# A change to a kernel

A Trainium2 kernel in raw Bass. Each change is traced through the code before it is run; then its result is given, and at the end why.

## The inputs

From the reference program:

~~~python
D_MODEL = 2048
BATCH = 1
SEQ = 256
DEPTH = 2
D_MIX = D_MODEL
GROUP = D_MIX // 4
MLA_HEADS = 4
MLA_NOPE = 128
MLA_ROPE = 64
MLA_V = GROUP // MLA_HEADS
MLA_QK = MLA_NOPE + MLA_ROPE
Q_LORA = 512
KV_LORA = 256
ROPE_BASE = 10000.0
ATT_BLOCK = 128
SC_WIDTH = GROUP
SC_K = 3
CF_WIDTH = GROUP
CF_K = 31
RET_HEADS = 4
RET_DV = GROUP // RET_HEADS
RET_DK = RET_DV // 2
RET_CHUNK = 128
D_FF = 5632
FFN_K = 3
PLE_DIM = 256
EPS = 1e-6
IN_SIZES = (Q_LORA, KV_LORA, MLA_ROPE,
            SC_WIDTH, SC_WIDTH, SC_WIDTH,
            CF_WIDTH, CF_WIDTH,
            RET_HEADS * RET_DK, RET_HEADS * RET_DK,
            RET_HEADS * RET_DV, RET_HEADS * RET_DV)
N_IN = sum(IN_SIZES)
F32 = jnp.float32
D_MIX_2 = D_MODEL
N_GROUPS = 4
GROUP_W = D_MIX_2 // N_GROUPS
HEAD_DIM = 128
N_HEADS = GROUP_W // HEAD_DIM
DIFF_QK_DIM = HEAD_DIM // 2
MOBA_BLOCK = 256
MOBA_TOPK = 3
MOBA_Q_CHUNK = 64
GLA_DK = HEAD_DIM // 2
GLA_DV = HEAD_DIM
GLA_RANK = 16
GLA_TAU = 16.0
Q_BLOCK = 128
def setup_inputs(seed=0):
    out = dict(first_inputs(seed))
    for name, value in second_inputs(seed + 1).items():
        if name != "x":
            out[name + "_2"] = value
    return out
def setup_inputs(seed=0):
    import zlib
    import numpy as np
    out = dict(_drawn_inputs(seed))
    spreads = {}
    factors = {'g_qa': 8.0,
     'g_kva': 8.0,
     'g_qn': 8.0,
     'g_kn': 8.0,
     'g_cf_ln': 5.729,
     'b_cf_ln': 6.252,
     'g_ret': 6.941,
     'g_ffn': 2.857,
     'g_pe': 8.0,
     'norm_g_2': 4.63,
     'fox_fb_2': 64.0,
     'diff_lam_2': 6.033,
     'diff_norm_g_2': 8.0,
     'gla_ba_2': 5.877,
     'gla_norm_g_2': 8.0,
     'final_norm_g_2': 7.635}
    for name, (base, spread) in spreads.items():
        noise = np.random.default_rng([zlib.crc32(name.encode()), seed]).standard_normal(out[name].shape)
        drawn = base * np.exp(spread * noise) if base else spread * noise
        out[name] = jnp.asarray(drawn.astype(out[name].dtype))
    for name, factor in factors.items():
        out[name] = (out[name] * factor).astype(out[name].dtype)
    return out
~~~

## The kernel

This version passes the check below. Parts that the changes do not touch are left out, as marked.

~~~python
from contextlib import ExitStack
import numpy as np
import concourse.bass as bass
from concourse import mybir
F32 = mybir.dt.float32
F32R = mybir.dt.float32r
I32 = mybir.dt.int32
ALU = mybir.AluOpType
ACT = mybir.ActivationFunctionType
AX = mybir.AxisListType.X
P = 128
T = 256
D = 2048
DC = D // P
L = 2
F = 5632
FC = F // P
NG = 4
GC = FC // NG
HEADS = 4
DVE_CF, POOL_CF = (0, 1), (2, 3)
EPS = 1e-6
RAW = 4
PI = float(np.pi)
LEVELS = (128, 64, 32, 16, 8, 4, 2, 1)
FINE = (16, 8, 4, 2, 1, 0)
A_ZQ, A_ZKV, A_ZKR, A_SCB, A_SCC, A_SCH, A_CFA, A_CFG, A_RQ, A_RK, A_RV, A_RG = (
    0, 512, 768, 832, 1344, 1856, 2368, 2880, 3392, 3648, 3904, 4416)
B_FQ, B_FF, B_FG, B_DQ, B_MQ, B_GQ, B_GA, B_GG = 0, 1536, 1540, 2052, 4100, 6148, 7172, 7188
def rotation(half, group):
    m = np.zeros((P, P), np.float32)
    for base in range(0, P, group):
        for i in range(half):
            m[base + half + i, base + i] = -1.0
            m[base + i, base + half + i] = 1.0
    return m
def rope_rows(rot, group):
    inv = (np.float32(500000.0) ** (-np.arange(0, rot, 2, dtype=np.float32) / np.float32(rot))).astype(np.float32)
    ang = (np.arange(T, dtype=np.float32)[:, None] * inv[None, :]).astype(np.float32)
    cos, sin = np.ones((P, T), np.float32), np.zeros((P, T), np.float32)
    for base in range(0, P, group):
        for i in range(rot):
            cos[base + i] = np.cos(ang[:, i % (rot // 2)].astype(np.float64))
            sin[base + i] = np.sin(ang[:, i % (rot // 2)].astype(np.float64))
    return cos, sin
# ... lines 46 to 69 left out
CONST = constant_blocks()
CONST_AT, CONST_W = {}, 0
# ... lines 72 to 74 left out
TABLES = np.concatenate(rope_rows(16, 64) + rope_rows(32, 128), 1)
for _k, _n in enumerate(("cos_diff", "sin_diff", "cos_moba", "sin_moba")):
    CONST_AT[_n] = (CONST_AT["decay0"][0] + _k * T, T)
VECTORS = (("g_mix", 16), ("g_qa", 4), ("g_kva", 2), ("g_qn", 2), ("g_kn", 2), ("w_sc", 12), ("w_cf", 124),
# ... lines 79 to 81 left out
class Run:
    def __init__(self, name, w, kt, m, count, col, src, k0=0, loop=False):
        self.name, self.w, self.kt, self.m, self.count, self.col = name, w, kt, m, count, col
        self.src, self.k0, self.loop, self.first = src, k0, loop, 0
def build(nc, d, out):
    with ExitStack() as ctx:
        _build(nc, d, out, ctx)
    return nc
def _build(nc, d, out, ctx):
    def sb(name, shape, dt=F32):
        return ctx.enter_context(nc.sbuf_tensor(name, shape, dt))
    x = sb("x", [P, DC, T])
    H = sb("H", [P, DC, 2 * T], F32R)
    raw = sb("raw", [P, RAW, 2048])
    whi = sb("whi", [P, 2, 2048], F32R)
    wlo = sb("wlo", [P, 2, 2048], F32R)
# ... lines 98 to 108 left out
    rms = sb("rms", [P, T])
    act_f = sqtmp
    rstd = sb("rstd", [P, 2 * T])
    tmp = sb("tmp", [P, 4, T])
# ... lines 113 to 121 left out
    area = nc.sbuf_tensor("z", [P, 32, T], F32)
    z = area.__enter__()
    area_y = nc.sbuf_tensor("y", [P, DC, T], F32)
    y = area_y.__enter__()
    area_y.__exit__(None, None, None)
    area_cq = nc.sbuf_tensor("cq", [P, 6, 2 * T], F32R)
# ... lines 128 to 130 left out
    G = ctx.enter_context(nc.sbuf_tensor("G", [P, 2, GC, 2 * T], F32R))
    ctx.enter_context(nc.sbuf_tensor("rest_of_y", [P, 48 * T - 2 * GC * 2 * T], F32))
    bank = [ctx.enter_context(nc.psum_tensor(f"bank{b}", [P, 512], F32)) for b in range(4)]
    pS = ctx.enter_context(nc.psum_tensor("pS", [P, 512], F32))
    pT = ctx.enter_context(nc.psum_tensor("pT", [P, 512], F32))
    pO = ctx.enter_context(nc.psum_tensor("pO", [P, 512], F32))
    pX = ctx.enter_context(nc.psum_tensor("pX", [P, 512], F32))
    aux = [pS, pT, pO, pX]
    sems = {}
    def S(name):
        if name not in sems:
            sems[name] = ctx.enter_context(nc.semaphore(name))
        return sems[name]
    def C(name, a=0, b=None):
        at, w = CONST_AT[name]
        return cst[:, at + a:at + (w if b is None else b)]
# ... lines 147 to 153 left out
    def col(name, l, k=0):
        at = col_at[name, l] + k
        return cols[:, at:at + 1]
# ... lines 157 to 175 left out
    def straight(c0, step=P):
        return lambda i, j: c0 + (i * 4 + j) * step
    runs, by = [], {}
    def add(key, *a, **k):
        r = Run(key, *a, **k)
        r.first = sum(q.count for q in runs)
        runs.append(r)
        by[key] = r
# ... lines 184 to 195 left out
        up, down = d["w_up"][l], d["w_down"][l]
# ... lines 197 to 215 left out
    def run_of(n):
        for r in runs:
            if r.first <= n < r.first + r.count:
                return r
        return None
    def groups(eng, r, tail):
        full = (r.count - tail) // 4 if r.loop else 0
        if full >= 2:
            with eng.Fori(0, full) as i:
                for j in range(4):
                    yield i, j
        else:
            full = 0
        for k in range(4 * full, r.count):
            yield k // 4, k % 4
    def at_run(r, i, j, ahead=0):
        return run_of(r.first + 4 * i + j + ahead) if isinstance(i, int) else r
    Y_ORDER = [[12, 13, 14, 15, 4, 5, 6, 7, 0, 1, 2, 3, 8, 9, 10, 11],
               [12, 13, 14, 15, 0, 1, 2, 3, 4, 5, 6, 7, 8, 9, 10, 11]]
    def zd(k):
        return z[:, (28 + k) % 32, :]
    def decay_at(v):
        return small2[:] if v % 2 == 0 else tmp[:, 2, :]
    def advance(beside, stages=2):
        for _ in range(stages if beside is not None else 0):
            next(beside, None)
    def finish(beside):
        for _ in beside:
            pass
    block = ctx.enter_context(nc.Block())
    @block.sync
    def _(sp):
        xs = d["x"][0].rearrange("(b t) f -> t b f", t=P)
        sp.dma_start(z[:, 0:16, :].rearrange("p (b c) t -> p b (c t)", b=2), xs).then_inc(S("x_in"), 16)
        for r in runs:
            for i, j in groups(sp, r, 0):
# ... lines 252 to 256 left out
                sp.dma_start(raw[:, slot, 0:r.kt * r.m].rearrange("p (k m) -> p k m", m=r.m),
                             src).then_inc(S(f"raw{slot}"), 16)
        sp.wait_ge(S("out_stored"), 16 * 8)
    @block.gpsimd
    def _(pool):
# ... lines 262 to 267 left out
        def square_sum(final):
# ... lines 269 to 273 left out
            if done["tap"]:
                pool.wait_ge(S("cf_pool"), done["tap"])
            for c in range(DC):
                pool.wait_ge(*final(c))
# ... lines 278 to 290 left out
        def slab_of(key):
            return lambda c: (S("evac"), by[key].first + c + 1)
        def activations(l, g):
# ... lines 294 to 296 left out
            for i, j in groups(pool, r, 2):
                if j % 2 == 0:
                    continue
                pair = 2 * i + j // 2
                pool.wait_ge(S("evac"), r.first + 4 * i + j + 1)
                pool.wait_ge(S("gate_silu"), 1 + base + pair + 1)
                pool.wait_ge(S("g_ready"), 1 + base + pair)
                pool.tensor_tensor(act_f[:], tmp[:, 3, :], tmp[:, 2, :], ALU.mult).then_inc(S("act_f32"), 1)
                pool.wait_ge(S("g_hi"), base + pair + 1)
                gg = G[:, g % 2, bass.ds(pair, 1), :].rearrange("p a t -> p (a t)")
# ... lines 307 to 309 left out
        for l in range(L):
            pool.wait_ge(S("head_out"), 8 * l + HEADS)
            pool.wait_ge(S("square_sum"), done["norm"])
            for c in POOL_CF:
                pool.wait_ge(S("evac"), by["cfa", l].first + c + 1)
                u, o = z[:, 28 + c, :], z[:, 16 + c, :]
                for s in range(31):
                    if done["tap"]:
                        pool.wait_ge(S("cf_pool"), done["tap"])
                    done["tap"] += 1
                    w = col("w_cf", l, (30 - s) * 4 + c).to_broadcast([P, T - s])
                    pool.tensor_tensor(sqtmp[:, s:T], u[:, 0:T - s], w, ALU.mult).then_inc(S("cf_product"), 1)
                    pool.wait_ge(S("cf_product"), done["tap"])
                    before = o[:, s:T] if s else col("b_cf", l, c).to_broadcast([P, T])
                    pool.tensor_tensor(o[:, s:T], before, sqtmp[:, s:T], ALU.add).then_inc(S("cf_pool"), 1)
# ... lines 325 to 339 left out
                    e = decay_at(v)
                    pool.tensor_tensor(w4[:, 2 * (v % 2), :], z[:, 2 + c, :], e, ALU.mult)
                    pool.tensor_tensor(w4[:, 2 * (v % 2) + 1, :], z[:, c, :], e, ALU.mult).then_inc(S("level_ready"), 1)
            square_sum(slab_of(("wout", l)))
    @block.tensor
    def _(pe):
        cnt = {}
        def nth(name):
            cnt[name] = cnt.get(name, 0) + 1
            return cnt[name]
        def run(key, operand=None, beside=None):
            r = by[key]
            for i, j in groups(pe, r, 0):
                n = r.first + j
                pe.wait_ge(S("lo_ready"), n + 4 * i + 1)
                if not (isinstance(i, int) and n + 4 * i < 4):
                    pe.wait_ge(S("evac"), n + 4 * i - 3)
                b = bank[n % 4]
                for k in range(r.kt):
                    if k == r.kt * 6 // 8:
                        advance(beside, 1)
                    if operand is not None and (isinstance(i, int) and i == 0 and j == 0 or r.loop and j == 0):
                        operand(k)
                    w = slice(k * r.m, (k + 1) * r.m)
                    o = b[0:r.m, 0:T]
                    pe.matmul(o, whi[:, n % 2, w], r.src[:, k, 0:T], start=k == 0, stop=False)
                    pe.matmul(o, whi[:, n % 2, w], r.src[:, k, T:2 * T], start=False, stop=False)
                    last = pe.matmul(o, wlo[:, n % 2, w], r.src[:, k, 0:T], start=False, stop=k == r.kt - 1)
                last.then_inc(S("slab_done"), 1)
                advance(beside, 1)
        def transposed(pieces):
            for rnd in range(0, len(pieces), 4):
                k = nth("setup_round")
                if k > 4:
                    pe.wait_ge(S("x_chunk"), k - 4)
                for q, piece in enumerate(pieces[rnd:rnd + 4]):
                    last = pe.transpose(aux[(k - 1) % 4][:, q * P:(q + 1) * P], piece, C("ident"))
                last.then_inc(S("setup_turn"), 1)
        def norm_sum():
            k = nth("norm")
            pe.wait_ge(S("square_sum"), k)
            pe.matmul(pX[:, 0:T], ones[:], sqacc[:], start=True, stop=True).then_inc(S("norm_sum"), 1)
        def norm_beside():
            yield
            norm_sum()
            yield
        def h_ready(base):
            return lambda c: pe.wait_ge(S("h_ready"), base + c + 1)
        def y_ready(base, block_):
            return lambda c: pe.wait_ge(S("h_ready"), base + Y_ORDER[block_].index(c) + 1)
        def sum_features(src, chunks, dst, wait, rows_=P):
            pe.wait_ge(*wait)
            for c in range(chunks):
                last = pe.matmul(dst, ones[0:rows_, :], src(c), start=c == 0, stop=c == chunks - 1)
            last.then_inc(S("feature_sum"), 1)
        def token_sums(srcs):
            for s, parts in enumerate(srcs):
                for t in range(2):
                    for m, (src, n) in enumerate(parts):
                        last = pe.matmul(pX[:, 2 * s + t:2 * s + t + 1], src[0:n, t * P:(t + 1) * P], ones[0:n, 0:1],
                                         start=m == 0, stop=m == len(parts) - 1, skip_group_check=True)
            last.then_inc(S("feature_sum"), 1)
        def spread(n):
            pe.wait_ge(S("inverted"), nth("spread"))
            for c in range(n):
                last = pe.matmul(pX[:, c * P:(c + 1) * P], inv_rms[:, c:c + 1].to_broadcast([P, P]), C("ident"),
                                 start=True, stop=True, skip_group_check=True)
            last.then_inc(S("spread"), 1)
        def head_sum():
            pe.wait_ge(S("head_sq"), nth("head_sq"))
            token_sums([[(small2, P)]])
        def scores(pairs, wait):
            k = nth("scores")
            pe.wait_ge(*wait)
            if k > 1:
                pe.wait_ge(S("masked"), k - 1)
            for a, b, q0, w in ((0, P, 0, P), (P, 3 * P, P, T)):
                for m, (q, kk) in enumerate(pairs):
                    last = pe.matmul(pS[:, a:b], q[:, q0:q0 + P], kk[:, 0:w], start=m == 0, stop=m == len(pairs) - 1)
            last.then_inc(S("scores"), 1)
        def turn_probs(unit):
            k = nth("turn")
            pe.wait_ge(S("probs"), k)
            for b in range(3):
                last = pe.transpose(pT[:, b * P:(b + 1) * P], soft[:, unit, b * P:(b + 1) * P], C("ident"))
            last.then_inc(S("probs_turned"), 1)
        def turn_v(v):
            k = nth("turn_v")
            if k > 1:
                pe.wait_ge(S("head_out"), k - 1)
            for b in range(2):
                last = pe.transpose(pO[:, T + b * P:T + (b + 1) * P], v[:, b * P:(b + 1) * P], C("ident"))
            last.then_inc(S("v_turned"), 1)
        def prob_v():
            k = nth("pv")
            pe.wait_ge(S("probT"), k)
            pe.wait_ge(S("vtok"), k)
            pe.matmul(pO[:, 0:T], vtok[:, 0:P], probT[:, 0:T], start=True, stop=False)
            pe.matmul(pO[:, P:T], vtok[:, P:T], probT[:, T:384], start=False, stop=True).then_inc(S("head_pv"), 1)
        def rotate(mats, wait):
            pe.wait_ge(*wait)
            for o, (lhs, src) in enumerate(mats):
                last = pe.matmul(pX[0:lhs.shape[1], o * T:(o + 1) * T], lhs, src, start=o == 0, stop=True,
                                 skip_group_check=True)
            last.then_inc(S("rotated"), 1)
        def free_rotate(lhs, src):
            k = nth("rope")
            if k > 1:
                pe.wait_ge(S("rope_done"), k - 1)
            pe.matmul(pX[:, 0:T], lhs, src, start=True, stop=True).then_inc(S("rotated"), 1)
        def heads(qkv, fox=None):
            def first(h):
                q, kk, _ = qkv[h]
                if fox is None:
                    scores([(q, kk)], (S("rope_done"), cnt["ropes"]))
                else:
                    fox_scores(h, q, kk, fox)
# ... lines 457 to 467 left out
        def fox_scores(h, q, kk, l):
            k = nth("scores")
            pe.wait_ge(S("fox_cum"), l + 1)
            if k > 1:
                pe.wait_ge(S("masked"), k - 1)
            pick = C("ident")[0:HEADS, h:h + 1].to_broadcast([HEADS, T])
            for a, b, q0, w in ((0, P, 0, P), (P, 3 * P, P, T)):
                pe.matmul(pS[:, a:b], q[:, q0:q0 + P], kk[:, 0:w], start=True, stop=False)
                pe.matmul(pS[:, a:b], w4[0:HEADS, 0, q0:q0 + P], pick[:, 0:w], start=False, stop=False)
                last = pe.matmul(pS[:, a:b], pick[:, q0:q0 + P], w4[0:HEADS, 1, 0:w], start=False, stop=True)
            last.then_inc(S("scores"), 1)
        def ret_heads(l):
            yield
            yield
            pe.wait_ge(S("evac"), by["ret", l].first + 4)
            for h in range(2):
                for s in range(2):
# ... lines 485 to 514 left out
            def sums():
                pe.wait_ge(S("mla_sq"), nth("mla"))
                token_sums([[(w4[:, 2 * m, :], P), (w4[:, 2 * m + 1, :], 64)] for m in range(2)])
# ... lines 518 to 539 left out
        def ropes(lhs, key, chunk):
            pe.wait_ge(S("head_out"), cnt["pv"])
            for c in range(8):
                pe.wait_ge(S("evac"), by[key].first + c + 1)
                free_rotate(lhs, z[:, (chunk + c) % 32, :])
                yield
            cnt["ropes"] = cnt["rope"]
        def gla_heads(l):
            yield
            yield
            for c in range(2):
                pe.wait_ge(S("evac"), by["glaa", l].first + 1)
                pe.wait_ge(S("tables_in"), 32)
                last = pe.matmul(pX[:, c * T:(c + 1) * T], wa2[:, l, c * P:(c + 1) * P], small[0:16, :],
# ... lines 554 to 596 left out
        def fox_heads(l):
            yield
            yield
            yield
            yield
            yield from heads([(z[:, 12 + h, :], z[:, 16 + h, :], z[:, 20 + h, :]) for h in range(HEADS)], l)
            yield from ropes(C("rot_diff"), ("diff", l), 28)
# ... lines 604 to 606 left out
            def first(h, s):
                q, kk = zd(h)[64 * s:64 * s + 64], zd(4 + h)[64 * s:64 * s + 64]
                scores([(q, kk)], (S("rope_done"), cnt["ropes"]))
# ... lines 610 to 635 left out
        zc = z[:, 16:20, :].rearrange("p a t -> p (a t)")
# ... lines 637 to 702 left out
    def _(act):
        cnt = {}
        def nth(name):
            cnt[name] = cnt.get(name, 0) + 1
            return cnt[name]
        def link(ins):
            k = nth("link")
            ins.then_inc(S("act_order"), 1)
            act.wait_ge(S("act_order"), k)
        def split_hi(r, i, j, ahead):
            rr = at_run(r, i, j, ahead)
            if rr is None:
                return
            n = r.first + j + ahead
            w = rr.kt * rr.m
            act.wait_ge(S(f"raw{n % RAW}"), 16 * (n // RAW + 1 + i))
            act.activation(whi[:, n % 2, 0:w], raw[:, n % RAW, 0:w], ACT.Copy).then_inc(S("hi_ready"), 1)
        def run(key, beside=None):
            r = by[key]
            for i, j in groups(act, r, 2):
                act.wait_ge(S("slab_done"), r.first + j + 4 * i + 1)
                split_hi(r, i, j, 2)
                yield i, j
                advance(beside)
        def root(dst, src, mean):
            act.activation(dst, src, ACT.Sqrt, scale=mean, bias=eps[:]).then_inc(S("root"), 1)
        def norm():
            act.wait_ge(S("norm_sum"), nth("norm"))
            act.activation(rms[:], pX[:, 0:T], ACT.Sqrt, scale=1.0 / D, bias=eps[:]).then_inc(S("rms"), 1)
        def h_hi(src, name, base):
            for c in range(DC):
                if name:
                    act.wait_ge(S(name), base + c + 1)
                act.activation(H[:, c, 0:T], src(c), ACT.Copy).then_inc(S("h_hi"), 1)
        def y_hi(block_, lo, hi):
            for c in Y_ORDER[block_][lo:hi]:
                act.activation(H[:, c, 0:T], y[:, c, :], ACT.Copy).then_inc(S("h_hi"), 1)
        def norm_h():
            k = nth("norm_h")
            norm()
            h_hi(lambda c: tmp[:, c % 4, :], "h_f32", DC * (k - 1))
        def x_hi(g, l, name, base):
            for c in range(DC):
                act.wait_ge(S(name), base + (c // 2 + 1 if name == "x_chunk" else c + 1))
                act.activation(H[:, c, 0:T], x[:, c, :], ACT.Copy, scale=col(g, l, c)).then_inc(S("h_hi"), 1)
        def exp_rows(unit):
            k = nth("exp")
            act.wait_ge(S("row_max"), k)
            for b, (lo, hi) in enumerate(((0, P), (P, 384))):
                last = act.activation(soft[:, unit, lo:hi], soft[:, unit, lo:hi], ACT.Exp,
                                      bias=stat[:, 4 * unit + b:4 * unit + b + 1],
                                      accum_out=stat[:, 4 * unit + 2 + b:4 * unit + 3 + b])
            last.then_inc(S("exp"), 1)
        def take_probs():
            k = nth("take")
            act.wait_ge(S("probs_turned"), k)
            if cnt["v"] > 1:
                act.wait_ge(S("head_pv"), cnt["v"] - 1)
            act.activation(probT[:], pT[:, 0:384], ACT.Copy).then_inc(S("probT"), 1)
        def take_v():
            k = nth("v")
            act.wait_ge(S("v_turned"), k)
            if k > 1:
                act.wait_ge(S("head_pv"), k - 1)
            act.activation(vtok[:], pO[:, T:2 * T], ACT.Copy).then_inc(S("vtok"), 1)
        def square_head():
            act.wait_ge(S("head_pv"), cnt["v"])
            act.activation(small2[:], pO[:, 0:T], ACT.Square).then_inc(S("head_sq"), 1)
        def root_head():
            act.wait_ge(S("feature_sum"), nth("fs"))
            root(rstd[:, 0:T], pX[:, 0:T], 1.0 / P)
        def root_tokens(columns, mean):
            act.wait_ge(S("feature_sum"), nth("fs"))
            if "spread" in cnt:
                act.wait_ge(S("spread"), cnt["spread"])
            nth("spread")
            root(inv_rms[:, 0:columns], pX[:, 0:columns], mean)
        def heads():
            exp_rows(0)
            yield
            for h in range(HEADS):
                take_v()
                if h + 1 < HEADS:
                    exp_rows((h + 1) % 2)
                yield
                take_probs()
                yield
                yield
        def gates(key, chunk, first=0, beside=None):
            for i, j in run(key, beside):
                k = 4 * i + j
                if k >= first:
                    act.wait_ge(S("evac"), by[key].first + k + 1)
                    act.activation(z[:, (chunk + k) % 32, :], z[:, (chunk + k) % 32, :],
                                   ACT.Silu).then_inc(S("gate"), 1)
        def ret_heads(l):
# ... lines 799 to 810 left out
            yield
            act.wait_ge(S("evac"), by["zkr", l].first + 1)
            act.activation(w4[:], z[:, 0:4, :], ACT.Square).then_inc(S("lora_sq"), 1)
            yield
# ... lines 815 to 825 left out
        def mla_heads(l):
            def squares(h):
                if h:
                    act.wait_ge(S("mla_rope"), cnt["mla"])
                act.activation(w4[:, 0, :], z[:, h, :], ACT.Square)
                act.activation(w4[0:64, 1, :], z[0:64, 4 + h, :], ACT.Square)
                act.activation(w4[:, 2, :], z[:, 8 + 2 * h, :], ACT.Square)
                act.activation(w4[0:64, 3, :], small[0:64, :], ACT.Square).then_inc(S("mla_sq"), 1)
            act.wait_ge(S("evac"), by["kv", l].first + 8)
            squares(0)
            yield
# ... lines 837 to 888 left out
        def fox_heads(l):
            act.wait_ge(S("fox_x"), l + 1)
            f = w4[0:HEADS, :, :]
            link(act.activation(f[:, 2, :], small2[0:HEADS, :], ACT.Abs))
            link(act.activation(f[:, 2, :], f[:, 2, :], ACT.Exp, scale=-1.0))
            act.activation(f[:, 2, :], f[:, 2, :], ACT.Ln, bias=1.0).then_inc(S("fox_ln"), 1)
            yield
            yield
            yield from heads()
# ... lines 898 to 916 left out
        zc = z[:, 16:20, :].rearrange("p a t -> p (a t)")
        for part, tile, v, w in vector_loads():
            act.dma_start(zc[part:part + v.shape[0], tile * P:tile * P + w], v).then_inc(S("vec_in"), 16)
        act.dma_start(z[:, 20:24, :].rearrange("p (l b) f -> p l b f", l=L)[:, 0],
                      d["p"][0, 0].rearrange("(b t) f -> t b f", t=P)).then_inc(S("p_in"), 16)
# ... lines 922 to 940 left out
        for l in range(L):
            gates(("ret", l), 16, 8)
            beside = ret_heads(l)
            for key in ("zq", "zkr", "cfg", "cfa"):
                for i, j in run((key, l), beside):
                    if key == "cfg":
                        act.wait_ge(S("evac"), by["cfg", l].first + 4 * i + j + 1)
                        act.activation(z[:, 8 + 4 * i + j, :], z[:, 8 + 4 * i + j, :],
                                       ACT.Sigmoid).then_inc(S("cf_gate"), 1)
# ... lines 950 to 959 left out
            act.activation(z[:, 20:24, :], z[:, 16:20, :], ACT.Square).then_inc(S("cf_sq"), 1)
            act.wait_ge(S("evac"), by["sc", l].first + 12)
            act.wait_ge(S("head_out"), 8 * (l + 1))
            y_hi(0, 0, 12)
# ... lines 964 to 974 left out
            for g in range(NG + 1):
                if g < NG:
                    base = (l * NG + g) * GC
                    for i, j in run(("up", l, g)):
                        pair = base + 2 * i + j // 2
                        if j % 2 == 0:
                            act.wait_ge(S("evac"), by["up", l, g].first + 4 * i + j + 1)
                            act.activation(tmp[:, 2, :], tmp[:, 1, :], ACT.Silu).then_inc(S("gate_silu"), 1)
                        else:
                            act.wait_ge(S("act_f32"), 1 + pair + 1)
# ... lines 985 to 993 left out
            for i, j in run(("pg", l)):
                act.wait_ge(S("evac"), by["pg", l].first + 4 * i + j + 1)
                act.activation(tmp[:, 1, :], tmp[:, 0, :], ACT.Sigmoid).then_inc(S("pe_gate"), 1)
            x_hi(*(("g_mix", 1) if l == 0 else ("norm_g_2", 0)), "gated", DC * l)
            norm()
# ... lines 999 to 1002 left out
        for l in range(L):
# ... lines 1004 to 1026 left out
            if l == 0:
                x_hi("norm_g_2", 1, "evac", by["wout", l].first)
            norm()
        for rnd in range(8):
# ... lines 1031 to 1035 left out
    def _(dve):
        cnt = {}
        def nth(name):
            cnt[name] = cnt.get(name, 0) + 1
            return cnt[name]
        def link(ins, name="dve_order"):
            k = nth(name)
            ins.then_inc(S(name), 1)
            dve.wait_ge(S(name), k)
        def split_lo(r, i, j, ahead):
            rr = at_run(r, i, j, ahead)
            if rr is None:
                return
            n = r.first + j + ahead
            w = rr.kt * rr.m
            dve.wait_ge(S("hi_ready"), n + 4 * i + 1)
            dve.tensor_tensor(wlo[:, n % 2, 0:w], raw[:, n % RAW, 0:w], whi[:, n % 2, 0:w].bitcast(F32),
                              ALU.subtract).then_inc(S("lo_ready"), 1)
        def run(key, beside=None):
            r = by[key]
            for i, j in groups(dve, r, 2):
                dve.wait_ge(S("slab_done"), r.first + j + 4 * i + 1)
                yield i, j, bank[(r.first + j) % 4]
                split_lo(r, i, j, 2)
                advance(beside)
        def to_z(key, chunk, m=P, scaled=True, beside=None):
            for i, j, b in run(key, beside):
                o = z[0:m, (chunk + 4 * i + j) % 32, :]
                if scaled:
                    dve.tensor_tensor(o, b[0:m, 0:T], rms[0:m, :], ALU.mult).then_inc(S("evac"), 1)
                else:
                    dve.tensor_copy(o, b[0:m, 0:T]).then_inc(S("evac"), 1)
        def rooted(n=T, o=0):
            dve.wait_ge(S("root"), nth("root"))
            link(dve.reciprocal(rstd[:, o:o + n], rstd[:, o:o + n]))
        def inverse():
            dve.wait_ge(S("rms"), nth("rms"))
            link(dve.reciprocal(rms[:], rms[:]))
        def invert(columns):
            dve.wait_ge(S("root"), nth("root"))
            dve.reciprocal(inv_rms[:, 0:columns], inv_rms[:, 0:columns]).then_inc(S("inverted"), 1)
        def norm_h(g, l):
            inverse()
            k0 = DC * (nth("norm_h") - 1)
            h0 = DC * (nth("h") - 1)
            def rest(c):
                dve.wait_ge(S("h_hi"), h0 + c + 1)
                dve.tensor_tensor(H[:, c, T:2 * T], tmp[:, c % 4, :], H[:, c, 0:T].bitcast(F32),
                                  ALU.subtract).then_inc(S("h_ready"), 1)
            for c in range(DC):
                dve.scalar_tensor_tensor(tmp[:, c % 4, :], x[:, c, :], col(g, l, c), rms[:],
                                         ALU.mult, ALU.mult).then_inc(S("h_f32"), 1)
                if c:
                    dve.wait_ge(S("h_f32"), k0 + c)
                    rest(c - 1)
            dve.wait_ge(S("h_f32"), k0 + DC)
            rest(DC - 1)
        def x_lo(g, l):
            h0 = DC * (nth("h") - 1)
            for c in range(DC):
                dve.wait_ge(S("h_hi"), h0 + c + 1)
                dve.scalar_tensor_tensor(H[:, c, T:2 * T], x[:, c, :], col(g, l, c), H[:, c, 0:T].bitcast(F32),
                                         ALU.mult, ALU.subtract).then_inc(S("h_ready"), 1)
        def scaled(dst, b, m=P):
            return dve.tensor_tensor(dst, b[0:m, 0:T], rms[0:m, :], ALU.mult)
        def y_lo(block_, lo, hi):
            for k in range(lo, hi):
                c = Y_ORDER[block_][k]
                dve.wait_ge(S("h_hi"), DC * cnt["h"] + k + 1)
                dve.tensor_tensor(H[:, c, T:2 * T], y[:, c, :], H[:, c, 0:T].bitcast(F32),
                                  ALU.subtract).then_inc(S("h_ready"), 1)
        def residual(key):
            for i, j, b in run(key):
                xc = x[:, bass.ds(4 * i + j, 1), :].rearrange("p a t -> p (a t)")
                dve.tensor_tensor(xc, xc, b[:, 0:T], ALU.add).then_inc(S("evac"), 1)
        def link_in_loop(ins, i, j, per=1, at=0):
            k = cnt.get("looplink", 0) + (4 * i + j) * per + at + 1
            ins.then_inc(S("dve_loop_order"), 1)
            dve.wait_ge(S("dve_loop_order"), k)
        def loops_end(r, per=1):
            cnt["looplink"] = cnt.get("looplink", 0) + r.count * per
        def mask_max(unit, scale):
            k = nth("mask")
            dve.wait_ge(S("scores"), k)
            link(dve.scalar_tensor_tensor(soft[:, unit, :], pS[:, 0:384], scale, C("causal"), ALU.mult, ALU.add),
                 "masked")
            dve.tensor_reduce(stat[:, 8:9], soft[:, unit, 0:P], AX, ALU.max)
            link(dve.tensor_reduce(stat[:, 9:10], soft[:, unit, P:384], AX, ALU.max))
            link(dve.tensor_scalar(stat[:, 4 * unit:4 * unit + 2], stat[:, 8:10], -1.0, None, ALU.mult), "row_max")
        def probs(lam=None, unit=0):
            if lam is None:
                dve.wait_ge(S("exp"), nth("expw"))
                link(dve.reciprocal(stat[:, 10:12], stat[:, 4 * unit + 2:4 * unit + 4]))
                dve.tensor_scalar(soft[:, unit, 0:P], soft[:, unit, 0:P], stat[:, 10:11], None, ALU.mult)
                dve.tensor_scalar(soft[:, unit, P:384], soft[:, unit, P:384], stat[:, 11:12], None,
                                  ALU.mult).then_inc(S("probs"), 1)
            else:
                nth("expw")
                dve.wait_ge(S("exp"), nth("expw"))
# ... lines 1135 to 1140 left out
                dve.tensor_tensor(soft[:, 0, :], soft[:, 0, :], soft[:, 1, :], ALU.add).then_inc(S("probs"), 1)
        def head_out(dst, gate=None):
            k = nth("out")
            dve.wait_ge(S("head_pv"), k)
            if gate is None:
                dve.tensor_copy(dst, pO[:, 0:T]).then_inc(S("head_out"), 1)
            else:
                dve.wait_ge(S("gate"), nth("gate"))
                dve.tensor_tensor(dst, pO[:, 0:T], gate, ALU.mult).then_inc(S("head_out"), 1)
        def head_normed(dst, gate, g, scale=1.0):
            nth("out")
            dve.wait_ge(S("spread"), nth("spread"))
            dve.wait_ge(S("gate"), nth("gate"))
            link(dve.scalar_tensor_tensor(sq2[:], gate, g, pX[:, 0:T], ALU.mult, ALU.mult))
            dve.scalar_tensor_tensor(dst, pO[:, 0:T], scale, sq2[:], ALU.mult, ALU.mult).then_inc(S("head_out"), 1)
        sq2 = tmp[:, 0, :]
        def rope(src, cos, sin, px, rows_=P):
            link(dve.tensor_tensor(tmp[0:rows_, 1, :], px, sin, ALU.mult))
            link(dve.tensor_tensor(src, src, cos, ALU.mult))
            return dve.tensor_tensor(src, src, tmp[0:rows_, 1, :], ALU.add)
        def heads(outs, scale):
            mask_max(0, scale)
            yield
            for h in range(HEADS):
                probs(None, h % 2)
                if h + 1 < HEADS:
                    mask_max((h + 1) % 2, scale)
                yield
                yield
                head_out(*outs[h])
                yield
        def cf_taps(l):
            for c in DVE_CF:
                u, o = z[:, 28 + c, :], z[:, 16 + c, :]
                link(dve.tensor_scalar(o, u, col("w_cf", l, 30 * 4 + c), col("b_cf", l, c), ALU.mult, ALU.add),
                     "cf_taps")
                yield
                for s in range(1, 31):
                    link(dve.scalar_tensor_tensor(o[:, s:T], u[:, 0:T - s], col("w_cf", l, (30 - s) * 4 + c),
                                                  o[:, s:T], ALU.mult, ALU.add), "cf_taps")
                    yield
# ... lines 1182 to 1187 left out
            def normed(h):
                head_normed(y[:, 12 + h, :], z[:, 24 + h, :], col("g_ret", l, h))
# ... lines 1190 to 1252 left out
        def ropes(cos, sin, chunk):
            for c in range(8):
                dve.wait_ge(S("rotated"), nth("rot"))
                link(rope(z[:, (chunk + c) % 32, :], cos, sin, pX[:, 0:T]), "rope_done")
                yield
# ... lines 1258 to 1328 left out
            def normed(h):
                head_normed(y[:, 4 + h, :], zd(12 + h), col("diff_norm_g_2", l), 1.0 - li)
# ... lines 1331 to 1398 left out
        for l in range(L):
# ... lines 1400 to 1402 left out
            for i, j, b in run(("zkr", l), beside):
                scaled(small[0:64, :], b, 64).then_inc(S("evac"), 1)
            to_z(("cfg", l), 8, beside=beside)
            for i, j, b in run(("cfa", l), beside):
                c = 4 * i + j
                dve.wait_ge(S("cf_gate"), 4 * l + c + 1)
                link(scaled(z[:, 28 + c, :], b))
                dve.tensor_tensor(z[:, 28 + c, :], z[:, 28 + c, :], z[:, 8 + c, :], ALU.mult).then_inc(S("evac"), 1)
            finish(beside)
            taps = cf_taps(l)
# ... lines 1413 to 1416 left out
            for i, j, b in run(("sc", l), beside):
                k = 4 * i + j
                advance(taps, 8)
                if k < 8:
                    scaled(y[:, 4 + k, :] if k < 4 else z[:, 20 + k, :], b).then_inc(S("evac"), 1)
                else:
                    c = k - 8
                    link(scaled(tmp[:, 3, :], b))
                    u, o = z[:, 24 + c, :], tmp[:, 2, :]
                    link(dve.tensor_tensor(u, u, tmp[:, 3, :], ALU.mult))
                    link(dve.tensor_scalar(o, u, col("w_sc", l, 8 + c), None, ALU.mult))
                    for s in (1, 2):
                        link(dve.scalar_tensor_tensor(o[:, s:T], u[:, 0:T - s], col("w_sc", l, (2 - s) * 4 + c),
                                                      o[:, s:T], ALU.mult, ALU.add))
                    dve.tensor_tensor(y[:, 4 + c, :], y[:, 4 + c, :], o, ALU.mult).then_inc(S("evac"), 1)
            finish(taps)
            finish(beside)
            dve.wait_ge(S("feature_sum"), (4 + 2 + 4 + 2) * l + 4 + 2 + 4 + 1)
            for c in range(4):
                o = z[:, 16 + c, :]
                link(dve.scalar_tensor_tensor(o, pX[:, 0:T], -1.0 / 512, o, ALU.mult, ALU.add), "cf_centred")
            y_lo(0, 0, 12)
            rooted()
            for c in range(4):
                o = z[:, 16 + c, :]
                dve.scalar_tensor_tensor(o, o, col("g_cf_ln", l, c), rstd[:, 0:T],
                                         ALU.mult, ALU.mult).then_inc(S("cf_scaled"), 1)
            y_lo(0, 12, 16)
            nth("h")
            residual(("wo", l))
            norm_h("g_ffn", l)
            for g in range(NG + 1):
                if g < NG:
                    base = (l * NG + g) * GC
                    wc = col_at["w_ffn_conv", l] + g * GC
                    for i, j, b in run(("up", l, g)):
                        pr = 2 * i + j // 2
                        s = j % 2
                        tap = [cols[:, bass.ds(wc + t * 2 * FC + s * FC + pr, 1)] for t in range(3)]
                        o = tmp[:, 1, :] if s == 0 else tmp[:, 3, :]
                        dve.wait_ge(S("act_f32" if s else "gate_silu"), 1 + base + pr)
                        link_in_loop(dve.tensor_scalar(o, b[:, 0:T], tap[2], None, ALU.mult), i, j, 2, 0)
                        link_in_loop(dve.scalar_tensor_tensor(o[:, 1:T], b[:, 0:T - 1], tap[1], o[:, 1:T],
                                                              ALU.mult, ALU.add), i, j, 2, 1)
                        dve.scalar_tensor_tensor(o[:, 2:T], b[:, 0:T - 2], tap[0], o[:, 2:T],
                                                 ALU.mult, ALU.add).then_inc(S("evac"), 1)
                    loops_end(by["up", l, g], 2)
                if g:
                    residual(("down", l, g - 1))
            x_lo("g_pe", l)
            for i, j, b in run(("pe", l)):
                dve.tensor_copy(z[:, bass.ds(4 * i + j, 1), :].rearrange("p a t -> p (a t)"),
                                b[:, 0:T]).then_inc(S("evac"), 1)
            inverse()
            for i, j, b in run(("pg", l)):
                k = 4 * i + j
                dve.tensor_tensor(tmp[:, 0, :], b[:, 0:T], rms[:], ALU.mult).then_inc(S("evac"), 1)
                dve.wait_ge(S("pe_gate"), DC * l + k + 1)
                zc = z[:, bass.ds(k, 1), :].rearrange("p a t -> p (a t)")
                xc = x[:, bass.ds(k, 1), :].rearrange("p a t -> p (a t)")
                link_in_loop(dve.tensor_tensor(tmp[:, 2, :], tmp[:, 1, :], zc, ALU.mult), i, j)
                dve.tensor_tensor(xc, xc, tmp[:, 2, :], ALU.add).then_inc(S("gated"), 1)
            loops_end(by["pg", l])
            x_lo(*(("g_mix", 1) if l == 0 else ("norm_g_2", 0)))
            inverse()
        for l in range(L):
            to_z(("gla", l), 0)
            for i, j, b in run(("glaa", l)):
                scaled(small[0:16, :], b, 16).then_inc(S("evac"), 1)
            to_z(("glag", l), 8)
            beside = gla_heads(l)
            to_z(("fox", l), 12, beside=beside)
            for i, j, b in run(("foxf", l), beside):
                scaled(small[0:HEADS, :], b, HEADS).then_inc(S("evac"), 1)
            to_z(("foxg", l), 24, beside=beside)
            finish(beside)
            beside = fox_heads(l)
            to_z(("diff", l), 28, beside=beside)
            finish(beside)
            beside = diff_heads(l)
            to_z(("moba", l), 12, beside=beside)
            finish(beside)
            for k, _ in enumerate(heads([(y[:, 8 + h, :], z[:, 24 + h, :]) for h in range(HEADS)], P ** -0.5)):
                y_lo(1, k, min(k + 1, 12))
            y_lo(1, 12, 16)
            nth("h")
            residual(("wout", l))
# ... lines 1504 to 1507 left out
        for c in range(DC):
            dve.scalar_tensor_tensor(z[:, c, :], x[:, c, :], col("final_norm_g_2", 0, c), rms[:],
                                     ALU.mult, ALU.mult).then_inc(S("final_chunk"), 1)
        for rnd in range(8):
# ... lines 1512 to 1514 left out
def kernel(**inputs):
    import concourse.bacc as bacc
    from concourse.bass_utils import run_bass_kernel_spmd
    nc = bacc.Bacc("TRN2", target_bir_lowering=False, num_devices=1)
    arrays, aps = {}, {}
    constants = {"const": np.concatenate(list(CONST.values()), 1), "tables": TABLES}
    for name, a in {**inputs, **constants}.items():
        a = np.ascontiguousarray(a)
        arrays[f"in_{name}"] = a
        aps[name] = nc.dram_tensor(f"in_{name}", a.shape, mybir.dt.from_np(a.dtype), kind="ExternalInput").ap()
    out = nc.dram_tensor("out_0", (1, T, D), F32, kind="ExternalOutput").ap()
# ... lines 1526 to 1529 left out
~~~

## The check

Each version is built for the chip and then run in the instruction-level simulator with its race detector on. The run must end, and the outputs must be finite and agree with the reference within bounds. A version can fail by a data race, a semaphore race, a deadlock, NaN or inf, wrong values, a read of memory that it has not written, or a refusal by the build. The simulator fills memory that was never written with NaN and refuses most reads of bytes that still belong to an earlier tile.

## Change 1, to the kernel above

~~~diff
--- before.py
+++ after.py
@@ -361,10 +361,9 @@
                     if operand is not None and (isinstance(i, int) and i == 0 and j == 0 or r.loop and j == 0):
                         operand(k)
                     w = slice(k * r.m, (k + 1) * r.m)
-                    o = b[0:r.m, 0:T]
-                    pe.matmul(o, whi[:, n % 2, w], r.src[:, k, 0:T], start=k == 0, stop=False)
-                    pe.matmul(o, whi[:, n % 2, w], r.src[:, k, T:2 * T], start=False, stop=False)
-                    last = pe.matmul(o, wlo[:, n % 2, w], r.src[:, k, 0:T], start=False, stop=k == r.kt - 1)
+                    pe.matmul(b[0:r.m, :], whi[:, n % 2, w], r.src[:, k, :], start=k == 0, stop=False)
+                    last = pe.matmul(b[0:r.m, 0:T], wlo[:, n % 2, w], r.src[:, k, 0:T], start=False,
+                                     stop=k == r.kt - 1)
                 last.then_inc(S("slab_done"), 1)
                 advance(beside, 1)
         def transposed(pieces):
@@ -1058,13 +1057,16 @@
                 yield i, j, bank[(r.first + j) % 4]
                 split_lo(r, i, j, 2)
                 advance(beside)
+        def folded(dst, b, m=P):
+            return dve.tensor_reduce(dst, b[0:m, :].rearrange("p (h t) -> p t h", h=2), AX, ALU.add)
         def to_z(key, chunk, m=P, scaled=True, beside=None):
             for i, j, b in run(key, beside):
                 o = z[0:m, (chunk + 4 * i + j) % 32, :]
                 if scaled:
-                    dve.tensor_tensor(o, b[0:m, 0:T], rms[0:m, :], ALU.mult).then_inc(S("evac"), 1)
+                    link(folded(o, b, m))
+                    dve.tensor_tensor(o, o, rms[0:m, :], ALU.mult).then_inc(S("evac"), 1)
                 else:
-                    dve.tensor_copy(o, b[0:m, 0:T]).then_inc(S("evac"), 1)
+                    folded(o, b, m).then_inc(S("evac"), 1)
         def rooted(n=T, o=0):
             dve.wait_ge(S("root"), nth("root"))
             link(dve.reciprocal(rstd[:, o:o + n], rstd[:, o:o + n]))
@@ -1097,7 +1099,8 @@
                 dve.scalar_tensor_tensor(H[:, c, T:2 * T], x[:, c, :], col(g, l, c), H[:, c, 0:T].bitcast(F32),
                                          ALU.mult, ALU.subtract).then_inc(S("h_ready"), 1)
         def scaled(dst, b, m=P):
-            return dve.tensor_tensor(dst, b[0:m, 0:T], rms[0:m, :], ALU.mult)
+            link(folded(dst, b, m))
+            return dve.tensor_tensor(dst, dst, rms[0:m, :], ALU.mult)
         def y_lo(block_, lo, hi):
             for k in range(lo, hi):
                 c = Y_ORDER[block_][k]
@@ -1107,7 +1110,9 @@
         def residual(key):
             for i, j, b in run(key):
                 xc = x[:, bass.ds(4 * i + j, 1), :].rearrange("p a t -> p (a t)")
-                dve.tensor_tensor(xc, xc, b[:, 0:T], ALU.add).then_inc(S("evac"), 1)
+                link_in_loop(dve.tensor_tensor(xc, xc, b[:, 0:T], ALU.add), i, j)
+                dve.tensor_tensor(xc, xc, b[:, T:2 * T], ALU.add).then_inc(S("evac"), 1)
+            loops_end(by[key])
         def link_in_loop(ins, i, j, per=1, at=0):
             k = cnt.get("looplink", 0) + (4 * i + j) * per + at + 1
             ins.then_inc(S("dve_loop_order"), 1)
@@ -1455,28 +1460,31 @@
                         tap = [cols[:, bass.ds(wc + t * 2 * FC + s * FC + pr, 1)] for t in range(3)]
                         o = tmp[:, 1, :] if s == 0 else tmp[:, 3, :]
                         dve.wait_ge(S("act_f32" if s else "gate_silu"), 1 + base + pr)
-                        link_in_loop(dve.tensor_scalar(o, b[:, 0:T], tap[2], None, ALU.mult), i, j, 2, 0)
-                        link_in_loop(dve.scalar_tensor_tensor(o[:, 1:T], b[:, 0:T - 1], tap[1], o[:, 1:T],
-                                                              ALU.mult, ALU.add), i, j, 2, 1)
-                        dve.scalar_tensor_tensor(o[:, 2:T], b[:, 0:T - 2], tap[0], o[:, 2:T],
+                        f = tmp[:, 0, :]
+                        dve.wait_ge(S("evac"), by["up", l, g].first + 4 * i + j)
+                        link_in_loop(folded(f, b), i, j, 3, 0)
+                        link_in_loop(dve.tensor_scalar(o, f, tap[2], None, ALU.mult), i, j, 3, 1)
+                        link_in_loop(dve.scalar_tensor_tensor(o[:, 1:T], f[:, 0:T - 1], tap[1], o[:, 1:T],
+                                                              ALU.mult, ALU.add), i, j, 3, 2)
+                        dve.scalar_tensor_tensor(o[:, 2:T], f[:, 0:T - 2], tap[0], o[:, 2:T],
                                                  ALU.mult, ALU.add).then_inc(S("evac"), 1)
-                    loops_end(by["up", l, g], 2)
+                    loops_end(by["up", l, g], 3)
                 if g:
                     residual(("down", l, g - 1))
             x_lo("g_pe", l)
             for i, j, b in run(("pe", l)):
-                dve.tensor_copy(z[:, bass.ds(4 * i + j, 1), :].rearrange("p a t -> p (a t)"),
-                                b[:, 0:T]).then_inc(S("evac"), 1)
+                folded(z[:, bass.ds(4 * i + j, 1), :].rearrange("p a t -> p (a t)"), b).then_inc(S("evac"), 1)
             inverse()
             for i, j, b in run(("pg", l)):
                 k = 4 * i + j
-                dve.tensor_tensor(tmp[:, 0, :], b[:, 0:T], rms[:], ALU.mult).then_inc(S("evac"), 1)
+                link_in_loop(folded(tmp[:, 0, :], b), i, j, 2, 0)
+                dve.tensor_tensor(tmp[:, 0, :], tmp[:, 0, :], rms[:], ALU.mult).then_inc(S("evac"), 1)
                 dve.wait_ge(S("pe_gate"), DC * l + k + 1)
                 zc = z[:, bass.ds(k, 1), :].rearrange("p a t -> p (a t)")
                 xc = x[:, bass.ds(k, 1), :].rearrange("p a t -> p (a t)")
-                link_in_loop(dve.tensor_tensor(tmp[:, 2, :], tmp[:, 1, :], zc, ALU.mult), i, j)
+                link_in_loop(dve.tensor_tensor(tmp[:, 2, :], tmp[:, 1, :], zc, ALU.mult), i, j, 2, 1)
                 dve.tensor_tensor(xc, xc, tmp[:, 2, :], ALU.add).then_inc(S("gated"), 1)
-            loops_end(by["pg", l])
+            loops_end(by["pg", l], 2)
             x_lo(*(("g_mix", 1) if l == 0 else ("norm_g_2", 0)))
             inverse()
         for l in range(L):
~~~

### Trace

**Step 1. Hunks in order.**
- PE `run`: two 256-column matmuls with `whi` become one 512-column matmul into `b[0:r.m, :]`; `wlo` still adds into `b[0:r.m, 0:T]`.
- DVE `folded` is new: `tensor_reduce` over `b[0:m, :]` viewed as `p t h`, h=2. `to_z` uses it, with `link` on `dve_order`.
- `scaled`: fold into `dst`, link, multiply in place by `rms`.
- `residual`: two adds into `xc`, one `link_in_loop` each, then `loops_end(by[key])`.
- `up`: `f = tmp[:, 0, :]`, a new self-wait on `evac`, three links per slab instead of two.
- `pe`: folded into z. `pg`: folded into `tmp[:, 0, :]`, multiplied in place, two links per slab.

**Step 2. Does the wide matmul accumulate correctly?** The bank is `[P, 512]` F32, 2048 bytes, exactly one bank, and 512 moving columns is the stated limit. Trip k=0: `start=True` clears the bits of the bank in the written quadrants, then writes all 512 columns. Columns 0–255 hold whi·hi, 256–511 hold whi·lo. `wlo` at k=0 has `start=False` and adds to 0–255, whose bits are now set. Trip k=8 of 16: both matmuls add. Trip k=15: the last matmul carries `stop=True` on 0–255 only, so no matmul that writes columns 256–511 carries a stop. The Trainium skill says `last_mm` behaves as flag 0x0, so no data depends on it. `prob_v` has the same shape: start on `pO[:, 0:T]`, stop on `pO[:, P:T]`, then columns 0–127 are read. The sum of the halves is the old three-term sum.

**Step 3. Are the operands ready and legal?** The old code read `T:2 * T` of `r.src[:, k]`, so those bytes were already needed after the same `operand(k)` wait on `h_ready`, which DVE raises after writing the lo half. `H`, `cq` and `G` all end in a `2 * T` dimension, so `:` is 512 wide. The assignments of `src` are left out; the verdict rests on these declarations.

**Step 4. Can PE overwrite a bank still being folded?** For slab n, PE waits `evac >= n - 3`. Slab 4 reuses bank 0 and waits for evac 1, raised by slab 0's multiply. That multiply issues after `link(folded(...))`, which waits for the fold to complete. In `residual` the second add, which reads `b[:, T:2 * T]`, carries `evac`, and the first was linked. In `pe` the fold itself carries it. In `up` the last tap carries it, after a linked fold. All reads of the bank end before the release.

**Step 5. Is the fold legal?** The view has partition dim m, then 256 elements at step 1, then 2 at step 256. Only dim 0 moves partitions, and element 511 is inside the row. There is one PSUM input and an SBUF F32 output of m×256 elements. `tensor_reduce` along X with add is an ordinary DVE operation, and the argument order matches `mask_max`. Both operands are fp32, so no low-precision accumulation arises. The following multiply has two SBUF inputs, all starting at partition 0.

**Step 6. Does `link` land inside a hardware loop?** `link` counts at trace time, so inside `Fori` it would wait for a stale value. `to_z` and `scaled` use it. Their consumers `cfa` and `sc` already call `link`, and `sc` tests `k < 8` in Python; `to_z` indexes with `% 32` by integer and several calls advance Python generators. `zkr`, `glaa` and `foxf` write one fixed destination, which fits a count of one. The looped kinds, those that index with `bass.ds`, get `link_in_loop` or no link at all.

**Step 7. Loop link counts.** `up` has 22 slabs (2·GC, GC=11). With base c: slab 0 waits c+1, c+2, c+3; slab 10 waits c+31 to c+33; slab 21 waits c+64 to c+66; `loops_end` adds 66. `residual` with 16 slabs: slab 0 waits c+1, slab 15 waits c+16, and 16 is added. `pg`: slab 0 waits c+1, c+2; slab 15 waits c+31, c+32; 32 is added. Every wait equals the number of increments issued, all on DVE. The two unrolled tail slabs use integer i with the same formula. In `up` the down residual starts after `loops_end`, so its base is current.

**Step 8. The new `evac` self-wait in `up`.** It asks for `first + 4 * i + j`. At slab 0 that is the total of all earlier runs; DVE issued each of those evacuations already, because slabs reach it in run order. At slab 10 it is the previous slab's last tap. It can always be met, and it keeps the fold from overwriting `f` while that tap still reads.

**Step 9. Is `tmp[:, 0, :]` free during `up`?** `norm_h` last writes it at c=12; ACT's read is covered by the `h_hi` wait in `rest(12)`. DVE's own read raises `h_ready`, which PE waits for in the first `up` slab, and DVE waits on that `slab_done`. During `up`, ACT touches rows 1 and 2, and the printed Pool lines rows 3 and 2. Lines 307 to 309 of `activations` are left out. Row 0 has no other user in the printed lines.

**Step 10. `pg`.** The fold of slab k+1 overwrites row 0 that ACT's Sigmoid read for slab k. DVE has waited `pe_gate >= DC * l + k + 1`, raised by that Sigmoid, which itself waited for the multiply's `evac`. So both the read and the in-place write are complete. The in-place multiply follows a linked fold.

**Step 11. In-place destinations elsewhere.** Can another engine see the unscaled fold in z, y, small or x? Printed readers such as `ropes`, `gates` and `x_hi` after `wout` wait on `evac`, which follows the multiply or the second add. In `cfa` the outer `link(scaled(...))` orders the gate product. In `sc`, `tmp[:, 3, :]` is refolded only after the linked product that read it.

**Step 12. Is any evacuation left reading only the first half?** The printed uses of `b` in `run` loops are `zkr`, `cfa`, `sc`, `glaa`, `foxf`, `up`, `pe`, `pg`, the residuals and `to_z`; all fold or add both halves. Lines 1400 to 1402 and 1413 to 1416 are left out and are not guessed at.

**Step 13. Weighing.** No printed line shows a fault. The riskiest new access is the DVE read of columns 256–511 of the bank, closed by `last.then_inc(S("slab_done"), 1)` on the last matmul in TensorE order and by `evac` on the final reader. Remaining doubt lies in left-out evacuations and builder checks of the reduce shape. The forecast is a pass.

Verdict before the run: it passes the check (chance of passing: 85 in 100).

### Result

The version passed the check. It also gave the right result on a Trainium2 chip.

## Why change 1 passed

A near version failed with a data race:

~~~text
RaceCondition: Single-core race (core 0)
WRITE(tmp) without proper synchronization with prior op READ(tmp) which is DVE instruction #545, but this WRITE is only synchronized with DVE instructions through #544.
Prior Instruction I-21241 : DVE TensorScalarPtr out=[dt.float32@tmp_set+258:[[1024, 128], [1, 254]]] in=[dt.float32@tmp_set:[[1024, 128], [1, 254]], dt.float32@cols_set:R[DVE_tmp_21246][[1024, 128], [1, 1]], dt.float32@tmp_set+258:[[1024, 128], [1, 254]]] op0=AluOpType.mult reverse0=False op1=AluOpType.add reverse1=False apply_transpose=False is_tensor_scalar_addr=False is_scalar_tensor_tensor=True is_tensor_tensor_scan=False negate_second_output=False  update:S[evac]++1
[cut]
~~~

From that version to this one:

~~~diff
--- before.py
+++ after.py
@@ -1462,4 +1462,5 @@
                         dve.wait_ge(S("act_f32" if s else "gate_silu"), 1 + base + pr)
                         f = tmp[:, 0, :]
+                        dve.wait_ge(S("evac"), by["up", l, g].first + 4 * i + j)
                         link_in_loop(folded(f, b), i, j, 3, 0)
                         link_in_loop(dve.tensor_scalar(o, f, tap[2], None, ALU.mult), i, j, 3, 1)
~~~

The easiest place to break was `f = tmp[:, 0, :]` in the `up` loop. The fold rewrites this one row on every slab, and the last tap of the slab before reads it as `f[:, 0:T - 2]`. That tap increments only `evac`. The loop links stop at the second tap, so without another wait DVE knows only that the second tap is done.

The neighbouring waits do not cover it. `slab_done` for slab n vouches for `evac` only up to n - 1, through the `lo_ready` wait. The `act_f32` wait before an odd slab concerns an earlier pair. The `gate_silu` wait before an even slab covers the Silu of the previous even slab's output.

`dve.wait_ge(S("evac"), by["up", l, g].first + 4 * i + j)` closes the gap: it equals the evacuations before this slab, so the previous last tap is complete.

The near version lacks only that line. Its message names the prior read, a `TensorScalarPtr` writing `tmp_set+258` (row 1 from column 2) and reading 254 elements at `tmp_set`, with `S[evac]++1`. That is the even slab's last tap. The write is known only through #544, not #545; likely it is the next slab's fold, though the printed part does not name it.

The deciding rule comes from the message: a DVE write to bytes that an earlier DVE instruction reads needs proper synchronization with that read, here the wait on `evac`. The passing kernel before the change read `b` in its taps and had no shared `f`.

The trace in hindsight. The forecast was right. Step 8 decided it: it names the wait and says it "keeps the fold from overwriting `f` while that tap still reads", which the near run confirms. Step 13 ranks columns 256–511 of the bank as riskiest, while the near run broke at `f`.

Step 7 is false in one count if all its runs are looped: "The two unrolled tail slabs" fits `up` with 22 slabs, 20 looped and 2 unrolled; a looped run of 16 leaves 4. Its link values recount correctly. Step 1 is loose on `residual`: read as one `link_in_loop` for each add it is false, since only the first add is linked and the second carries `evac`, as Steps 4 and 7 assume.

Steps 3, 9 and 12 rested partly on left-out lines. The pass settles for this input the wide accumulation, the reduce shape and the left-out evacuations; the chip result was also right.

To carry over. When a change routes each loop trip through one shared scratch row, check that the last reader in one trip is waited for before the first writer in the next, even when both are on DVE.
